# Two-layer trunk: windowed attention, spatial gating and gated feed-forward

A Trainium2 kernel in Tile, and a series of changes to it. Each change is traced through the code, then its result is given.

Two layers run attention over 128 keys, a spatial gating unit and a gated feed-forward; each big product is split into high and low `F32R` parts, and paired products use a Strassen-like scheme with heads P1, P5, P6, P2, P7, P4. `entries` lists the weight pieces of the big products: `Stream` loads them on the sync queue, splits them on ScalarE and VectorE and forms sums in place, a few entries ahead of the TensorE matmuls. Side work is queued with `after(n, fn)` and runs n ticks later; a tick follows each full entry or two single-bank entries. TensorE keeps the order of the code through `manual_schedule`, while Tile orders everything else by dependencies and slots. Activations share 25 `s4` slots, short-lived tiles five `t2` slots, and PSUM is divided among `acc`, `tr` and `at`.

## The inputs

The reference program's inputs, by name, type and shape:

~~~text
x: float32 [1, 256, 2048]
mix_norm: float32 [2, 2048]
w_in: float32 [2, 2048, 7680]
q_norm: float32 [2, 64]
k_norm: float32 [2, 64]
sinks: float32 [2, 16]
sgu_ln_g: float32 [2, 1024]
sgu_ln_b: float32 [2, 1024]
w_spatial: float32 [2, 8, 128, 128]
b_spatial: float32 [2, 8, 128]
w_attn_branch: float32 [2, 1024, 2048]
w_sgu_branch: float32 [2, 1024, 2048]
w_out: float32 [2, 2048, 2048]
ffn_norm: float32 [2, 2048]
w_gate: float32 [2, 2048, 5632]
w_up: float32 [2, 2048, 5632]
w_down: float32 [2, 5632, 2048]
~~~

## The kernel

This version passes the check below.

~~~python
from contextlib import ExitStack
import concourse.bass as bass
import concourse.tile as tile
from concourse import mybir
from concourse.masks import make_identity
from concourse._compat import with_exitstack
F32 = mybir.dt.float32
F32R = mybir.dt.float32r
AF = mybir.ActivationFunctionType
ALU = mybir.AluOpType
AX = mybir.AxisListType
P = 128
NT = 2
S = P * NT
D = 2048
DEPTH = 2
HD = 64
NQ = 16
NKV = 4
QW = NQ * HD
KVW = NKV * HD
G = 8
SW = G * P
FF = 5632
CW = 512
NCH = D // CW
EPS = 1e-6
B = 32
W_LOAD = 7
ROUNDS = ((0, 4), (4, 8), (8, 11))
WINO = 0
WINO_NORM = 7, 8, 10, 11, 12, 13
WINO_IN = 6, 7, 8, 12, 13, 14
WINO_FIRST = 6, 7, 8, 9, 10, 11
WINO_MIX = 6, 7, 9, 10, 11, 13
WINO_HID = 7, 8, 17, 18, 19, 20
W_SPLIT = 4
W_SUM = 6
W_FIRST, N_FIRST = 3, 10
N_WARM = 8
TT = 1
K_TURN = 7
Q_TURN = 7
W_TURN = 7
V_LATE = 0, 10
SCORES = (15, 19, 23, 27), (31, 36, 41, 46)
LOAD_BY = (1, 3, 4, 4)
FIRST_PART = [[(("kv", 0),), (("q", 0),)] + early + [(("v", 0),), (("v", 1),), (("gate", 1), ("u", 0)), (("u", 1), ("gate", 2)),
                                                  (("gate", 3), ("gate", 4))]
              for early in ([(("q", 1),), (("gate", 0),)], [(("q", 1), ("gate", 0))])]
GELU_A = 0.044715
GELU_C = 0.7978845608028654
@with_exitstack
def hybrid_trunk(ctx: ExitStack, tc: tile.TileContext, x, mix_norm, w_in, q_norm, k_norm, sinks,
                 sgu_ln_g, sgu_ln_b, w_spatial, b_spatial, w_attn_branch, w_sgu_branch, w_out,
                 ffn_norm, w_gate, w_up, w_down, cosine, sine, out):
    nc = tc.nc
    const = ctx.enter_context(tc.tile_pool(name="const", bufs=1))
    lay = ctx.enter_context(tc.tile_pool(name="lay", bufs=1))
    big = ctx.enter_context(tc.tile_pool(name="big", bufs=25))
    wraw = ctx.enter_context(tc.tile_pool(name="wraw", bufs=5))
    wsp = ctx.enter_context(tc.tile_pool(name="wsp", bufs=4))
    tmp = ctx.enter_context(tc.tile_pool(name="tmp", bufs=5))
    turned = ctx.enter_context(tc.tile_pool(name="turned", bufs=TT))
    small = ctx.enter_context(tc.tile_pool(name="small", bufs=4))
    ps_acc = ctx.enter_context(tc.tile_pool(name="ps_acc", bufs=4, space=bass.MemoryType.PSUM))
    ps_tr = ctx.enter_context(tc.tile_pool(name="ps_tr", bufs=2, space=bass.MemoryType.PSUM))
    ps_at = ctx.enter_context(tc.tile_pool(name="ps_at", bufs=2, space=bass.MemoryType.PSUM))
    names = [0]
    def nm(s):
        names[0] += 1
        return f"{s}_{names[0]}"
    def slot(shape, dt=F32, name="s"):
        return big.tile(shape, dt, tag="s4", name=nm(name))
    def temp(shape=(P, CW), name="t"):
        return tmp.tile(list(shape), F32, tag="t2", name=nm(name))
    def tiny(n, name, bufs=None):
        return small.tile([P, n], F32, tag=f"{name}{n}", name=nm(name), bufs=bufs)
    def cols_of(w_ap, n):
        return [w_ap[:, j * CW:(j + 1) * CW] for j in range(n)]
    O_KV, O_U, O_V, O_GATE = QW, QW + 2 * KVW, QW + 2 * KVW + SW, QW + 2 * KVW + 2 * SW
    NF = FF // CW
    class Plan:
        def __init__(self, key, head, body):
            self.key, self.head, self.body = key, head, body
            self.left = len(head) + len(body)
            self.paired = bool(head)
            self.opened, self.acc, self.calls = set(), {}, None
            for e in head + body:
                e["plan"] = self
            for e in body:
                if e["tag"] == "G":
                    self.last_g = e
    raw_no = [0]
    def load_of(w, h, tag="raw"):
        raw_no[0] += 1
        return raw_no[0], w, h, tag
    def half(w, h, tag):
        ld = load_of(w, h)
        return dict(tag=tag, h=h, loads=[ld], src=ld[0])
    def single(key, w):
        return Plan(key, [], [half(w, h, "X") for h in range(w.shape[0] // (2 * P))])
    def rows_of(raw, w, h):
        if w.shape[0] != QW or not any(w is a for a in by_heads):
            return [(raw, w[2 * h * P:2 * (h + 1) * P, :].rearrange("(k p) n -> p k n", p=P))]
        rows = w.rearrange("(c a k d) n -> c a d k n", c=2, a=2, d=HD)
        k = 2 * (h % 2)
        return [(raw[a * HD:(a + 1) * HD], rows[h // 2, a, :, k:k + 2]) for a in range(2)]
    def pair(key, wa, wb, by_unit=False):
        h1, h2 = 2 * WINO, 2 * WINO + 1
        l11, l12, l21, l22 = (load_of(w, h, t) for w, h, t in ((wa, h1, "k11"), (wb, h1, "k12"), (wa, h2, "k21"),
                                                              (wb, h2, "k22")))
        k11, k12, k21, k22 = l11[0], l12[0], l21[0], l22[0]
        rest = [h for h in range(wa.shape[0] // (2 * P)) if h // 2 != WINO]
        g, u = [half(wa, h, "G") for h in rest], [half(wb, h, "U") for h in rest]
        head = [dict(tag="P1", loads=[l11, l12], src=k11),
                dict(tag="P5", loads=[], sums=[(k11, k12, k11)], src=k11),
                dict(tag="P2", loads=[l21, l22], src=k21),
                dict(tag="P6", loads=[], sums=[(k11, k22, k11)], src=k11),
                dict(tag="P7", loads=[], sums=[(k12, k22, k12)], src=k12),
                dict(tag="P4", loads=[], sums=[(k21, k21, k11)], src=k21)]
        p3 = dict(tag="P3", loads=[], src=k22)
        body = g[:2] + [g[2], p3] + g[3:] + u
        g[1]["then"] = "open"
        if by_unit:
            body = g[:2] + [p3] + u[:2]
            g[0]["then"] = g[1].pop("then")
            for i in range(2, len(rest), 2):
                body += g[i:i + 2] + u[i:i + 2]
        return Plan(key, head, body)
    plans, by_heads = [], []
    for l in range(DEPTH):
        wl = w_in[l]
        def of_in(kind, c):
            o = {"kv": O_KV, "q": 0, "v": O_V, "u": O_U, "gate": O_GATE}[kind] + c * CW
            return wl[:, o:o + CW]
        for f in FIRST_PART[l]:
            plans.append((single if len(f) == 1 else pair)(("in", l), *(of_in(*c) for c in f)))
        by_heads += cols_of(w_attn_branch[l], NCH)
        plans += [single(("att", l), w) for w in by_heads[-NCH:]]
        sgu = [single(("sgu", l), w_sgu_branch[l, :, j * CW:(j + 1) * CW]) for j in range(NCH)]
        plans += [sgu[0], pair(("in", l), of_in("gate", 5), of_in("gate", 6)), sgu[1], sgu[2],
                  single(("in", l), of_in("gate", 7)), sgu[3]]
        c_ = cols_of(w_out[l], NCH)
        plans += [pair(("mix", l), c_[j], c_[j + 1]) for j in range(0, NCH, 2)]
        for r, (f0, f1) in enumerate(ROUNDS):
            for f in range(f0, f1):
                plans.append(pair(("ffn", l), w_gate[l, :, f * CW:(f + 1) * CW], w_up[l, :, f * CW:(f + 1) * CW], f == 0))
            c_ = cols_of(w_down[l, f0 * CW:f1 * CW, :], NCH)
            plans += [pair(("hid", l, r), c_[j], c_[j + 1], j == 0) for j in range(0, NCH, 2)]
    entries = []
    for p in plans:
        if p.head:
            h, n = p.head, min(6, len(ahead.body))
            t = [entries.pop() for _ in range(n)][::-1]
            if n == 6:
                order = [t[0], h[0], t[1], h[1], t[2], t[3], h[3], h[2], t[4], h[4], t[5], h[5]]
            else:
                order = [h[0], t[0], h[1], t[1], h[3], h[2], t[2], h[4], t[3], h[5]]
            ahead_of = order[order.index(h[3]) - 1]
            ahead_of["loads"] = ahead_of["loads"] + h[2].pop("loads")
            h[2]["loads"] = []
            entries += order
        entries += p.body
        ahead = p
    class Stream:
        def __init__(self):
            self.raws, self.parts = {}, []
            self.asked = self.summed = self.at = 0
        def load(self, upto):
            while self.asked < min(upto, len(entries)):
                for key, w, h, tag in entries[self.asked]["loads"]:
                    raw = wraw.tile([P, 2, CW], F32, tag=tag, name=nm("raw"), bufs=None if tag == "raw" else 1)
                    for dst, src in rows_of(raw, w, h):
                        if self.raws:
                            self.loaded = nc.sync.dma_start(dst, src)
                        else:
                            for i in range(2):
                                self.loaded = nc.sync.dma_start(dst[:, i:i + 1], src[:, i:i + 1])
                    self.raws[key] = raw
                self.asked += 1
        def add(self, upto):
            while self.summed < min(upto, len(entries)):
                for d, x, y in entries[self.summed].get("sums", ()):
                    with tc.issue_after(self.last.ins):
                        self.last = nc.vector.tensor_tensor(out=self.raws[d], in0=self.raws[x], in1=self.raws[y],
                                                            op=ALU.subtract)
                self.summed += 1
        def split(self, upto):
            while len(self.parts) < min(upto, len(entries)):
                e = entries[len(self.parts)]
                raw = self.raws[e["src"]]
                hi = wsp.tile([P, 2, CW], F32R, tag="hi", name=nm("whi"))
                lo = wsp.tile([P, 2, CW], F32R, tag="lo", name=nm("wlo"))
                one = len(self.parts) < 2
                for i in ([slice(0, 1), slice(1, 2)] if one else [slice(0, 2)]):
                    nc.scalar.activation(hi[:, i, :], raw[:, i, :], AF.Copy)
                    self.last = nc.vector.tensor_tensor(out=lo[:, i, :], in0=raw[:, i, :], in1=hi[:, i, :].bitcast(F32),
                                            op=ALU.subtract)
                self.parts.append((hi, lo))
        def next(self):
            self.load(self.at + W_LOAD)
            self.split(self.at + (W_FIRST if self.at < N_FIRST else W_SPLIT))
            self.add(self.at + W_SUM)
            self.at += 1
            return self.parts[self.at - 1]
    stream = Stream()
    steps = []
    slot_no = [0]
    def after(n, fn):
        steps.append((slot_no[0] + n, fn))
    def tick():
        slot_no[0] += 1
        due = [s for s in steps if s[0] <= slot_no[0]]
        steps[:] = [s for s in steps if s[0] > slot_no[0]]
        for _, fn in sorted(due, key=lambda s: s[0]):
            with tc.issue_after(stream.last.ins):
                fn()
    xs = const.tile([P, NT, D], F32, name="xs")
    for c in range(NCH):
        for t in range(NT):
            nc.sync.dma_start(xs[:, t, c * CW:(c + 1) * CW],
                              x[0, t * P:(t + 1) * P, c * CW:(c + 1) * CW])
        stream.load(LOAD_BY[c])
    first_rows = temp((16, P), "first_rows")
    nc.scalar.dma_start(first_rows, mix_norm[0].rearrange("(k p) -> k p", p=P))
    ident = const.tile([P, P], F32, name="ident")
    make_identity(nc, ident)
    warm = temp((P, P), "warm")
    nc.vector.memset(warm, 0.0)
    table = const.tile([P, 1], F32, name="table")
    nc.scalar.activation(table, warm[:, :1], AF.Copy)
    pw_ = ps_at.tile([P, P], F32, tag="at", name="pwarm")
    for i in range(N_WARM):
        nc.tensor.matmul(pw_, warm, warm, start=True, stop=True)
    pf = ps_at.tile([P, CW], F32, tag="at", name="pf")
    nc.tensor.transpose(pf[:, :16], first_rows, ident[:16, :16])
    first_cols = const.tile([P, 16], F32, name="first_cols")
    nc.vector.tensor_copy(first_cols, pf[:, :16])
    neg_half = const.tile([P, 24], F32, name="neg_half")
    nc.gpsimd.memset(neg_half, -0.5)
    def bcast(dst, row):
        nc.gpsimd.dma_start(dst, row.unsqueeze(0).to_broadcast([P, row.shape[0]]))
    def rsqrt(dst, src, n):
        nc.gpsimd.tensor_tensor(out=dst, in0=src, in1=neg_half[:, :n], op=ALU.pow)
    units_at = {}
    turn_of = [0]
    debt, odd = [0], [False]
    def block(units, h, t):
        k, tt = 2 * (h % 2), slice(t * P, (t + 1) * P)
        return units[h // 2][0][:, k:k + 2, tt], units[h // 2][1][:, k:k + 2, tt]
    def banks(p, which):
        if which not in p.acc:
            other = p.paired and p.key[0] != "in" and which == "a"
            if other or p.key[0] == "in":
                odd[0] = other and not odd[0]
            pool, tag = (ps_at, "at") if other and odd[0] else (ps_acc, "acc")
            p.acc[which] = [pool.tile([P, CW], F32, tag=tag, name=nm("acc")) for _ in range(NT)]
        return p.acc[which]
    def add_product(p, ps, u, w, low_first=False):
        (uh, ul), (hi, lo) = u, w
        first = id(ps) not in p.opened
        p.opened.add(id(ps))
        for kk in range(2):
            a, b = uh[:, kk, :], ul[:, kk, :]
            for n, part in enumerate((lo, hi) if low_first else (hi, lo)):
                nc.tensor.matmul(ps, a, part[:, kk, :], start=first and kk + n == 0, stop=False, skip_group_check=True)
            nc.tensor.matmul(ps, b, hi[:, kk, :], start=False, stop=kk == 1, skip_group_check=True)
    def step():
        e = entries[stream.at]
        p, tag = e["plan"], e["tag"]
        units = units_at[p.key]
        w = stream.next()
        if tag in "XGU":
            ps = banks(p, "b" if tag == "U" else "a")
            todo = [(ps[t], block(units, e["h"], t)) for t in range(NT)]
        else:
            sh, sl = units[WINO][2:]
            which, t, form = {"P1": ("a", 1, (0, 0)), "P2": ("a", 0, (1, 0)), "P6": ("a", 1, 1), "P7": ("a", 1, 2),
                              "P4": ("a", 1, (1, 1)), "P5": ("a", 0, 0), "P3": ("b", 0, 3)}[tag]
            todo = [(banks(p, which)[t], (sh[:, form], sl[:, form]) if isinstance(form, int)
                     else block(units, 2 * WINO + form[0], form[1]))]
        for ps, u in todo:
            add_product(p, ps, u, w, tag in ("P4", "P7"))
        a, b = p.acc.get("a"), p.acc.get("b")
        if tag == "P5":
            p.kept = slot([P, 2, CW], name="kept")
            nc.scalar.activation(p.kept[:, 1, :], a[0], AF.Copy)
            nc.scalar.activation(a[0], a[1], AF.Copy)
        elif tag in ("P6", "P7"):
            nc.vector.tensor_tensor(out=p.kept[:, int(tag == "P7"), :], in0=a[1], in1=p.kept[:, 1, :], op=ALU.add)
        if "then" in e:
            for t, ps in enumerate(banks(p, "b")):
                nc.scalar.activation(ps, p.kept[:, t, :], AF.Copy)
                p.opened.add(id(ps))
        p.left -= 1
        if e is getattr(p, "last_g", None):
            p.calls[0](a)
        if p.left == 0 and p.paired:
            p.calls[1](b)
        debt[0] += len(todo)
        if debt[0] >= 2:
            debt[0] -= 2
            if p.left or p.paired:
                tick()
    def run(key):
        p = plans[turn_of[0]]
        turn_of[0] += 1
        assert p.key == key
        return p
    def product(key):
        p = run(key)
        while p.left:
            step()
        return p.acc["a"]
    def product_pair(key, on_a, on_b):
        p = run(key)
        p.calls = (on_a, on_b)
        while p.left:
            step()
    def turn(dst, src, queue):
        box = turned.tile([P, 4, 4, NT, B], F32, tag="box", name=nm("box"))
        iv = src.rearrange("p t (k j c) -> p t k j c", j=4, c=B)
        def blocks(t):
            nc.vector.transpose(box[:, :, :, t, :].rearrange("p j k r -> p k j r"), iv[:, t])
        def gather():
            for j in range(4):
                for i in range(4):
                    queue.dma_start(dst[j * B:(j + 1) * B, i], box[i * B:(i + 1) * B, j])
        blocks(0)
        after(1, lambda: (blocks(1), gather()))
    def transposed(units, c, src, cols=None, on_pe=False, wino=None, again=False, queue=None, late=0):
        uh, ul = units[c] if again else (slot([P, 4, S], F32R, "uh"), slot([P, 4, S], F32R, "ul"))
        def view(ap):
            return ap.rearrange("p k (t i r) -> p (k t) i r", t=NT, r=B)
        def parts(k0, n, src_t):
            if cols is None:
                h, l, s_ = view(uh[:, k0:k0 + n, :]), view(ul[:, k0:k0 + n, :]), src_t(0, n)
                nc.scalar.activation(h, s_, AF.Copy)
                nc.vector.tensor_tensor(out=l, in0=s_, in1=h.bitcast(F32), op=ALU.subtract)
                return
            for k in range(n):
                nc.scalar.activation(view(uh[:, k0 + k:k0 + k + 1, :]), src_t(k, 1), AF.Copy,
                                     scale=cols[:, k0 + k:k0 + k + 1])
            for k in range(n):
                h, l, s_ = view(uh[:, k0 + k:k0 + k + 1, :]), view(ul[:, k0 + k:k0 + k + 1, :]), src_t(k, 1)
                for t in range(NT):
                    nc.vector.scalar_tensor_tensor(out=l[:, t], in0=s_[:, t], scalar=cols[:, k0 + k:k0 + k + 1],
                                                   in1=h[:, t].bitcast(F32), op0=ALU.mult, op1=ALU.subtract)
        if on_pe:
            for b in range(2):
                pt = ps_tr.tile([P, 2, S], F32, tag="tr", name=nm("pt"))
                for kk in range(2):
                    k = 2 * b + kk
                    for t in range(NT):
                        nc.tensor.transpose(pt[:, kk, t * P:(t + 1) * P], src[:, t, k * P:(k + 1) * P], ident)
                parts(2 * b, 2, lambda k, step, pt=pt: view(pt[:, k:k + step, :]))
            units[c] = (uh, ul)
            return
        tt = slot([P, 4, 4, NT, B], name="tt")
        turn(tt, src, queue or nc.gpsimd)
        def blocks_of(k0):
            return lambda k, step: tt[:, :, k0 + k:k0 + k + step].rearrange("p i k t r -> p (k t) i r")
        if not wino:
            def done():
                parts(2, 2, blocks_of(2))
                units[c] = (uh, ul)
            after(6 + late, lambda: parts(0, 2, blocks_of(0)))
            after(7 + late, done)
            return
        flat = {}
        def scaled(k0):
            if k0 == 0:
                flat["a"] = slot([P, 4, S], name="flat")
            for k in range(k0, k0 + 2):
                nc.scalar.activation(view(flat["a"][:, k:k + 1, :]), blocks_of(k)(0, 1), AF.Copy,
                                     scale=1.0 if cols is None else cols[:, k:k + 1])
        def split_(h, l, f):
            nc.scalar.activation(h, f, AF.Copy)
            nc.vector.tensor_tensor(out=l, in0=f, in1=h.bitcast(F32), op=ALU.subtract)
        def whole():
            if not again:
                split_(uh, ul, flat["a"])
                units[c] = (uh, ul)
        def sums(n):
            if n == 0:
                flat["s"] = slot([P, 4, 2, P], name="sums")
            ss = flat["s"]
            a11, a12, a21, a22 = (flat["a"][:, 2 * k:2 * k + 2, t * P:(t + 1) * P] for t in range(NT) for k in range(2))
            for o, x0, x1, op in ((0, a21, a22, ALU.add), (1, ss[:, 0], a11, ALU.subtract),
                                  (2, a11, a21, ALU.subtract), (3, a12, ss[:, 1], ALU.subtract))[2 * n:2 * n + 2]:
                nc.vector.tensor_tensor(out=ss[:, o], in0=x0, in1=x1, op=op)
        def finished():
            sh = slot([P, 4, 2, P], F32R, "sh")
            sl = slot([P, 4, 2, P], F32R, "sl")
            split_(sh, sl, flat["s"])
            units[c] = (uh, ul, sh, sl)
        for n, fn in zip(wino, (lambda: scaled(0), lambda: scaled(2), whole,
                                lambda: sums(0), lambda: sums(1), finished)):
            after(n, fn)
    class Norm:
        def __init__(self, cols, soon=False):
            self.cols, self.soon = cols, soon
            self.ss = [tiny(NCH, f"ss{t}", 2) for t in range(NT)]
            self.units = [None] * NCH
        def squares(self, c):
            for t in range(NT):
                junk = temp(name="junk")
                nc.scalar.activation(junk, xs[:, t, c * CW:(c + 1) * CW], AF.Square,
                                     accum_out=self.ss[t][:, c:c + 1])
        def unit(self, c, on_pe=False, again=False):
            transposed(self.units, c, xs[:, :, c * CW:(c + 1) * CW], cols=self.cols[:, 4 * c:4 * c + 4],
                       on_pe=on_pe, again=again,
                       wino=None if c != WINO or on_pe else WINO_FIRST if again else WINO_IN if self.soon else
                       WINO_NORM)
        def finish(self):
            self.r, self.rh, self.rr = [], [], []
            for t in range(NT):
                v = tiny(1, f"var{t}", 2)
                nc.vector.tensor_reduce(out=v, in_=self.ss[t], axis=AX.X, op=ALU.add)
                nc.vector.tensor_scalar(out=v, in0=v, scalar1=1.0 / D, scalar2=EPS, op0=ALU.mult, op1=ALU.add)
                r_ = tiny(1, f"rstd{t}", 2)
                rsqrt(r_, v, 1)
                rh = tiny(1, f"rhalf{t}", 2)
                nc.vector.tensor_scalar(out=rh, in0=r_, scalar1=0.5, scalar2=None, op0=ALU.mult)
                rr = tiny(1, f"rr{t}", 2)
                nc.vector.tensor_tensor(out=rr, in0=r_, in1=rh, op=ALU.mult)
                self.r.append(r_)
                self.rh.append(rh)
                self.rr.append(rr)
    norm = Norm(first_cols)
    units_at["in", 0] = norm.units
    norm.unit(0, True)
    stream.split(W_FIRST)
    after(1, lambda: norm.unit(1, True))
    after(3, lambda: norm.unit(2, True))
    after(5, lambda: norm.unit(3, True))
    for c in range(NCH):
        after(3 + c, lambda c=c: norm.squares(c))
    after(7, lambda: norm.finish())
    after(10, lambda: norm.unit(WINO, again=True))
    mask = const.tile([P, P], F32, name="mask")
    nc.gpsimd.memset(mask, 0.0)
    nc.gpsimd.affine_select(mask, mask, pattern=[[-1, P]], base=0, channel_multiplier=1,
                            compare_op=ALU.is_ge, fill=-1e30)
    causal = const.tile([P, P], F32, name="causal")
    nc.gpsimd.memset(causal, 1.0)
    nc.gpsimd.affine_select(causal, causal, pattern=[[1, P]], base=0, channel_multiplier=-1, compare_op=ALU.is_ge, fill=0.0)
    cs = const.tile([P, NT, HD // 2], F32, name="cs")
    sn = const.tile([P, NT, HD // 2], F32, name="sn")
    nc.gpsimd.dma_start(cs, cosine.rearrange("(t p) h -> p t h", p=P))
    nc.gpsimd.dma_start(sn, sine.rearrange("(t p) h -> p t h", p=P))
    NB = DEPTH * D // P
    NV = 2 * NB + DEPTH * G
    vrows = const.tile([NV, P], F32, name="vrows")
    nc.gpsimd.dma_start(vrows[:NB, :], mix_norm.rearrange("l (k p) -> (l k) p", p=P))
    nc.gpsimd.dma_start(vrows[NB:2 * NB, :], ffn_norm.rearrange("l (k p) -> (l k) p", p=P))
    nc.gpsimd.dma_start(vrows[2 * NB:, :], b_spatial.rearrange("l g i -> (l g) i"))
    vcols = const.tile([P, NV], F32, name="vcols")
    def mix_cols(l):
        return vcols[:, l * 16:(l + 1) * 16]
    def ffn_cols(l):
        return vcols[:, NB + l * 16:NB + (l + 1) * 16]
    def columns():
        pv = ps_tr.tile([P, CW], F32, tag="tr", name="pv")
        nc.tensor.transpose(pv[:, :NV], vrows, ident[:NV, :NV])
        nc.vector.tensor_copy(vcols, pv[:, :NV])
    after(11, columns)
    H2 = HD // 2
    class Layer:
        def __init__(self, l):
            self.l = l
            self.wr = [None] * 2
            self.gn = lay.tile([P, 2, HD], F32, tag="gn", name=f"gn{l}")
            bcast(self.gn[:, 0, :], q_norm[l])
            bcast(self.gn[:, 1, :], k_norm[l])
            self.snk = lay.tile([P, NQ], F32, tag="snk", name=f"snk{l}")
            bcast(self.snk, sinks[l])
        def fetch(self, i):
            l = self.l
            with tc.issue_after(stream.loaded.ins):
                if i < 2:
                    self.wr[i] = wr_ = temp((P, 4, P), "wsraw")
                    nc.sync.dma_start(wr_, w_spatial[l, 4 * i:4 * i + 4].rearrange("g i j -> i g j"))
                    nc.gpsimd.affine_select(wr_, wr_, pattern=[[0, 4], [-1, P]], base=0, channel_multiplier=1,
                                            compare_op=ALU.is_ge, fill=0.0)
                    return
                dst = slot([P, SW], name="ln")
                nc.sync.dma_start(dst, (sgu_ln_g, sgu_ln_b)[i - 2][l].unsqueeze(0).to_broadcast([P, SW]))
                if i == 2:
                    self.lng = dst
                else:
                    self.lnb = dst
        def tables(self, i):
            l, gn = self.l, self.gn
            if i == 0:
                self.signs()
            ca = lay.tile([P, NT, 2, H2], F32, tag=f"ca{i}", name=f"ca{l}_{i}")
            sa = lay.tile([P, NT, 2, H2], F32, tag=f"sa{i}", name=f"sa{l}_{i}")
            for t in range(NT):
                for hf in range(2):
                    g_same = gn[:, i, hf * H2:(hf + 1) * H2]
                    g_other = gn[:, i, (1 - hf) * H2:(2 - hf) * H2]
                    nc.vector.tensor_tensor(out=ca[:, t, hf, :], in0=cs[:, t, :], in1=g_same, op=ALU.mult)
                    nc.vector.scalar_tensor_tensor(out=sa[:, t, hf, :], in0=sn[:, t, :],
                                                   scalar=-1.0 if hf == 0 else 1.0, in1=g_other,
                                                   op0=ALU.mult, op1=ALU.mult)
            self.rope.append((ca, sa))
        def signs(self):
            l, gn = self.l, self.gn
            self.nsnk = lay.tile([P, NQ], F32, tag="nsnk", name=f"nsnk{l}")
            nc.vector.tensor_scalar(out=self.nsnk, in0=self.snk, scalar1=-1.0, scalar2=None, op0=ALU.mult)
            nc.vector.tensor_scalar(out=gn[:, 0, :], in0=gn[:, 0, :], scalar1=HD ** -0.5, scalar2=None, op0=ALU.mult)
            self.rope = []
        def spatial(self):
            self.wsT = slot([P, G, P], name="wsT")
            for b in range(2):
                pw = ps_tr.tile([P, 4, P], F32, tag="tr", name=nm("pw"))
                for g in range(4):
                    nc.tensor.transpose(pw[:, g, :], self.wr[b][:, g, :], ident)
                nc.vector.tensor_copy(self.wsT[:, 4 * b:4 * b + 4, :], pw)
    layer = [None] * DEPTH
    def prepare(l):
        layer[l] = pl = Layer(l)
        after(5, lambda: pl.tables(0))
        after(6, lambda: pl.tables(1))
    def fetch_large(pl):
        for n, i in ((13, 2), (17, 3), (21, 0), (25, 1)):
            after(n, lambda i=i: pl.fetch(i))
        after(34, pl.spatial)
    class Attention:
        def __init__(self, pl):
            self.pl = pl
            self.qT = [None] * 2
            self.attT = [None] * 2
            self.pT, self.out = {}, {}
        def rotate(self, src, n, rope, outs):
            ca, sa = rope
            v3 = src.rearrange("p t (n d) -> p t n d", d=HD)
            sq = slot([P, NT, n, HD], name="sq")
            rq = tiny(NT * n, "rq")
            def norms():
                nc.scalar.activation(sq.rearrange("p t n d -> p t (n d)"), src, AF.Square)
                ssq = tiny(NT * n, "ssq")
                nc.vector.tensor_reduce(out=ssq, in_=sq.rearrange("p t n d -> p (t n) d"), axis=AX.X, op=ALU.add)
                nc.vector.tensor_scalar(out=ssq, in0=ssq, scalar1=1.0 / HD, scalar2=EPS, op0=ALU.mult, op1=ALU.add)
                rsqrt(rq, ssq, NT * n)
            def scaled():
                nc.vector.tensor_tensor(
                    out=v3, in0=v3, op=ALU.mult,
                    in1=rq.rearrange("p (t n) -> p t n", n=n).unsqueeze(3).to_broadcast([P, NT, n, HD]))
            def swapped():
                for hf in range(2):
                    nc.vector.tensor_tensor(
                        out=sq[:, :, :, hf * H2:(hf + 1) * H2], in0=v3[:, :, :, (1 - hf) * H2:(2 - hf) * H2],
                        in1=sa[:, :, hf, :].unsqueeze(2).to_broadcast([P, NT, n, H2]), op=ALU.mult)
            def straight():
                nc.vector.tensor_tensor(
                    out=v3, in0=v3, op=ALU.mult,
                    in1=ca.rearrange("p t a h -> p t (a h)").unsqueeze(2).to_broadcast([P, NT, n, HD]))
            def joined():
                for o in (outs or [v3]):
                    nc.vector.tensor_tensor(out=o, in0=v3, in1=sq, op=ALU.add)
            for i, step in enumerate((norms, scaled, swapped, straight, joined)):
                after(1 + i, step)
        def keys(self, kv):
            self.kv = kv
            kd = slot([P, NT, NKV, 2, HD], name="kd")
            self.rotate(kv[:, :, :KVW], NKV, self.pl.rope[1], [kd[:, :, :, j, :] for j in range(2)])
            self.kT = slot([P, 4, NKV, NT, B], name="kT")
            after(K_TURN, lambda: turn(self.kT, kd.rearrange("p t n a d -> p t (n a d)"), nc.sync))
            after(K_TURN, lambda: nc.vector.tensor_tensor(out=kv[:, 0, :KVW], in0=kv[:, 1, KVW:], in1=kv[:, 0, KVW:],
                                                          op=ALU.subtract))
        def queries(self, c, q):
            self.rotate(q, NQ // 2, self.pl.rope[0], None)
            self.qT[c] = slot([P, 4, S], name="qT")
            self.attT[c] = None
            after(Q_TURN, lambda: self.turn_queries(c, q))
            for t in range(NT):
                for i in range(2):
                    after(SCORES[c][2 * t + i], lambda t=t, g=2 * c + i: self.scores(t, g))
                after(SCORES[c][2 * t + 1] + W_TURN + 3, lambda t=t: self.values(t, c))
        def turn_queries(self, c, q):
            tt = slot([P, 4, 4, NT, B], name="tt")
            def ordered(k):
                nc.scalar.activation(self.qT[c][:, k:k + 2].rearrange("p k (t i r) -> p (k t) i r", t=NT, r=B),
                                     tt[:, :, k:k + 2].rearrange("p i k t r -> p (k t) i r"), AF.Copy)
            turn(tt, q, nc.sync)
            after(5, lambda: ordered(0))
            after(6, lambda: ordered(2))
        def scores(self, t, g):
            nk = P * (t + 1)
            snk, nsnk = self.pl.snk, self.pl.nsnk
            pr4 = temp((P, 4, P), "pr")
            pr = pr4.rearrange("p (i j) k -> p i j k", j=2)
            for j in range(2):
                pscore = ps_at.tile([P, 2, S], F32, tag="at", name=nm("psc"))
                for i in range(2):
                    pair = 2 * g + i
                    nc.tensor.matmul(pscore[:, i, :nk],
                                     self.qT[pair // 4][j * HD:(j + 1) * HD, pair % 4, t * P:(t + 1) * P],
                                     self.kT[j * HD:(j + 1) * HD, :, g, :t + 1, :].rearrange("p i t r -> p t i r"),
                                     start=True, stop=True)
                mk = mask.unsqueeze(1).to_broadcast([P, 2, P])
                if t == 0:
                    nc.vector.tensor_tensor(out=pr[:, :, j, :], in0=pscore[:, :, :P], in1=mk, op=ALU.add)
                else:
                    nc.scalar.activation(pr[:, :, j, :], pscore[:, :, P:], AF.Copy)
                    nc.vector.copy_predicated(pr[:, :, j, :], mk.bitcast(mybir.dt.uint32), pscore[:, :, :P])
            mx = tiny(4, "mx")
            nc.vector.tensor_reduce(out=mx, in_=pr4, axis=AX.X, op=ALU.max)
            nm_ = tiny(4, "negm")
            nc.vector.scalar_tensor_tensor(out=nm_, in0=mx, scalar=-1.0, in1=nsnk[:, 4 * g:4 * g + 4],
                                           op0=ALU.mult, op1=ALU.min)
            es = tiny(4, "es")
            nc.vector.tensor_tensor(out=es, in0=nm_, in1=snk[:, 4 * g:4 * g + 4], op=ALU.add)
            nc.scalar.activation(es, es, AF.Exp)
            den = tiny(4, "den")
            for h in range(4):
                nc.scalar.activation(pr4[:, h, :], pr4[:, h, :], AF.Exp, bias=nm_[:, h:h + 1],
                                     accum_out=den[:, h:h + 1])
            nc.vector.tensor_tensor(out=den, in0=den, in1=es, op=ALU.add)
            rd = tiny(4, "rd")
            nc.vector.reciprocal(out=rd, in_=den)
            after(4, lambda: nc.vector.tensor_tensor(out=pr4, in0=pr4, in1=rd.unsqueeze(2).to_broadcast([P, 4, P]),
                                                     op=ALU.mult))
            after(W_TURN, lambda: self.weights(t, g, pr4))
        def weights(self, t, g, pr4):
            if g % 2 == 0:
                self.pT[t, g // 2] = [slot([P, 2, 4, P], name="pT") for _ in range(t + 1)]
            pT = self.pT[t, g // 2]
            pt = ps_tr.tile([P, 4, P], F32, tag="tr", name=nm("ppt"))
            for h in range(4):
                nc.tensor.transpose(pt[:, h, :], pr4[:, h, :], ident)
            nc.scalar.activation(pT[0][:, g % 2], pt, AF.Copy)
            if t == 1:
                nc.vector.tensor_tensor(out=pT[1][:, g % 2], in0=pt, in1=causal.unsqueeze(1).to_broadcast([P, 4, P]),
                                        op=ALU.mult)
        def values(self, t, c):
            if t == 0:
                self.out[c] = slot([P, 4, S], F32R, "uh"), slot([P, 4, S], F32R, "ul")
            units = self.out[c]
            po = ps_at.tile([P, 4, P], F32, tag="at", name=nm("po"))
            pT = self.pT[t, c]
            for k in range(t + 1):
                for a in range(2):
                    v = (1 - k) * KVW + (2 * c + a) * HD
                    nc.tensor.matmul(po[a * HD:(a + 1) * HD], self.kv[:, 0, v:v + HD], pT[k][:, a],
                                     start=k == 0, stop=k == t)
            uh, ul = (x[:, :, t * P:(t + 1) * P] for x in units)
            nc.scalar.activation(uh, po, AF.Copy)
            nc.vector.tensor_tensor(out=ul, in0=po, in1=uh.bitcast(F32), op=ALU.subtract)
            if t == NT - 1:
                self.attT[c] = units
    class Spatial:
        def __init__(self, pl, nrm):
            self.pl, self.nrm = pl, nrm
            self.vt, self.sguT = [None] * 2, [None] * 2
        def half(self, ps, name):
            dst = slot([P, NT, CW], name=name)
            for t in range(NT):
                nc.scalar.activation(dst[:, t, :], ps[t], AF.Copy, scale=self.nrm.rh[t])
            return dst
        def gelu(self, dst, t):
            xh = dst[:, t, :]
            sq = temp(name="sq")
            nc.scalar.activation(sq, xh, AF.Square, scale=2.0)
            nc.vector.scalar_tensor_tensor(out=sq, in0=sq, scalar=1.0 / GELU_A, in1=xh,
                                           op0=ALU.add, op1=ALU.mult)
            nc.scalar.activation(sq, sq, AF.Tanh, scale=2.0 * GELU_C * GELU_A)
            nc.vector.scalar_tensor_tensor(out=xh, in0=sq, scalar=1.0, in1=xh, op0=ALU.add, op1=ALU.mult)
        def v(self, c, ps):
            self.vt[c] = vt = self.half(ps, "v")
            for t in range(NT):
                after(V_LATE[c] + 1 + t, lambda t=t: self.gelu(vt, t))
                after(V_LATE[c] + 4 + 3 * t, lambda t=t: self.center(c, t))
        def center(self, c, t):
            vt = self.vt[c]
            st = tiny(4 * 6, "bst")
            mv = tiny(4 * 2, "mv")
            for g in range(4):
                nc.vector.bn_stats(out=st[:, 6 * g:6 * g + 6], in_=vt[:, t, g * P:(g + 1) * P])
                nc.vector.bn_aggr(out=mv[:, 2 * g:2 * g + 2], in_=st[:, 6 * g:6 * g + 6])
            mv2 = mv.rearrange("p (g a) -> p g a", a=2)
            ve = tiny(4, "ve")
            nc.vector.tensor_scalar(out=ve, in0=mv2[:, :, 1], scalar1=EPS, scalar2=None, op0=ALU.add)
            rv = tiny(4, "rv")
            rsqrt(rv, ve, 4)
            after(1, lambda: self.scaled(c, t, mv, rv))
        def scaled(self, c, t, mv, rv):
            vt = self.vt[c]
            for g in range(4):
                nc.vector.tensor_scalar(out=vt[:, t, g * P:(g + 1) * P], in0=vt[:, t, g * P:(g + 1) * P],
                                        scalar1=mv[:, 2 * g:2 * g + 1], scalar2=rv[:, g:g + 1],
                                        op0=ALU.subtract, op1=ALU.mult)
            after(1, lambda: self.shifted(c, t))
        def shifted(self, c, t):
            vt = self.vt[c]
            sl = slice(c * CW, (c + 1) * CW)
            nc.vector.tensor_tensor(out=vt[:, t, :], in0=vt[:, t, :], in1=self.pl.lng[:, sl], op=ALU.mult)
            nc.vector.tensor_tensor(out=vt[:, t, :], in0=vt[:, t, :], in1=self.pl.lnb[:, sl], op=ALU.add)
        def u(self, c, ps):
            ut = self.half(ps, "u")
            for t in range(NT):
                after(1 + t, lambda t=t: self.gelu(ut, t))
            for b in range(2):
                after(12 + 3 * b, lambda b=b: self.mix(c, b, ut))
            after(18 + 6 * c, lambda: transposed(self.sguT, c, ut, queue=nc.sync))
        def mix(self, c, b, ut):
            pg = ps_at.tile([P, 2, NT, P], F32, tag="at", name=nm("psg"))
            for i in range(2):
                g = 4 * c + 2 * b + i
                o = (2 * b + i) * P
                nc.tensor.matmul(pg[:, i], self.pl.wsT[:, g, :], self.vt[c][:, :, o:o + P], start=True, stop=True)
            for i in range(2):
                g = 4 * c + 2 * b + i
                o = (2 * b + i) * P
                u = ut[:, :, o:o + P]
                bc = 2 * NB + G * self.pl.l + g
                nc.vector.scalar_tensor_tensor(out=u, in0=pg[:, i], scalar=vcols[:, bc:bc + 1], in1=u,
                                               op0=ALU.add, op1=ALU.mult)
    def residual(key, nxt=None, scale=1.0, store=False):
        def chunk(j, sums):
            for t in range(NT):
                n = 2 if store and j == NCH - 1 else 1
                w = CW // n
                for i in range(n):
                    sl = slice(j * CW + i * w, j * CW + (i + 1) * w)
                    nc.vector.scalar_tensor_tensor(out=xs[:, t, sl], in0=sums[t][:, i * w:(i + 1) * w], scalar=scale,
                                                   in1=xs[:, t, sl], op0=ALU.mult, op1=ALU.add)
                    if store:
                        eng = nc.sync if i == 0 else nc.scalar
                        eng.dma_start(out[0, t * P:(t + 1) * P, sl], xs[:, t, sl])
            if nxt is not None:
                after(3 if j == NCH - 1 and not nxt.soon else 2, lambda: nxt.unit(j, j == NCH - 1 or j > 0 and nxt.soon))
                after(3, lambda: nxt.squares(j))
                if j == NCH - 1:
                    after(4, lambda: nxt.finish())
        for j in range(0, NCH, 2):
            product_pair(key, lambda sums: chunk(j, sums), lambda sums: chunk(j + 1, sums))
        return nxt
    prepare(0)
    for l in range(DEPTH):
        gates = {}
        att, spa = Attention(layer[l]), Spatial(layer[l], norm)
        units_at["att", l], units_at["sgu", l] = att.attT, spa.sguT
        fetch_large(layer[l])
        def taken(kind, c):
            def by(ps):
                if kind in ("v", "u"):
                    (spa.v if kind == "v" else spa.u)(c, ps)
                    return
                dst = slot([P, NT, CW], name=kind)
                for t in range(NT):
                    nc.scalar.activation(dst[:, t, :], ps[t], AF.Tanh if kind == "gate" else AF.Copy,
                                         scale=(norm.rh if kind == "gate" else norm.r)[t])
                if kind == "gate":
                    gates[c] = dst
                else:
                    att.keys(dst) if kind == "kv" else att.queries(c, dst)
            return by
        def projected(*chunks):
            if len(chunks) == 2:
                product_pair(("in", l), taken(*chunks[0]), taken(*chunks[1]))
            else:
                taken(*chunks[0])(product(("in", l)))
                tick()
        for chunks in FIRST_PART[l]:
            projected(*chunks)
        for j in range(NCH):
            ps = product(("att", l))
            ga = gates[j]
            for t in range(NT):
                nc.vector.scalar_tensor_tensor(out=ga[:, t, :], in0=ga[:, t, :], scalar=1.0, in1=ps[t],
                                               op0=ALU.add, op1=ALU.mult)
            tick()
        mT = units_at["mix", l] = [None] * NCH
        nxt = Norm(ffn_cols(l))
        units_at["ffn", l] = nxt.units
        for j in range(NCH):
            if j == 1:
                projected(("gate", 5), ("gate", 6))
            if j == 3:
                projected(("gate", 7))
            ps = product(("sgu", l))
            ga, gb = gates[j], gates[NCH + j]
            for t in range(NT):
                nc.vector.scalar_tensor_tensor(out=gb[:, t, :], in0=gb[:, t, :], scalar=1.0, in1=ps[t],
                                               op0=ALU.add, op1=ALU.mult)
                nc.vector.tensor_tensor(out=ga[:, t, :], in0=ga[:, t, :], in1=gb[:, t, :], op=ALU.add)
            after(2 + (j == NCH - 1), lambda j=j, ga=ga: transposed(mT, j, ga, on_pe=j == NCH - 1,
                                                                   wino=WINO_MIX if j == WINO else None,
                                                                   late=3 if j == NCH - 2 else 0))
            tick()
        norm = residual(("mix", l), nxt, scale=0.5)
        if l + 1 < DEPTH:
            after(28, lambda: prepare(l + 1))
        def hidden(hT, c):
            hid = slot([P, NT, CW], name="hid")
            def on_gate(g):
                for t in range(NT):
                    th = hid[:, t, :]
                    nc.scalar.activation(th, g[t], AF.Tanh, scale=norm.rh[t])
                    nc.vector.scalar_tensor_tensor(out=th, in0=th, scalar=1.0, in1=g[t], op0=ALU.add, op1=ALU.mult)
            def on_up(up):
                for t in range(NT):
                    nc.vector.scalar_tensor_tensor(out=hid[:, t, :], in0=up[t], scalar=norm.rr[t], in1=hid[:, t, :],
                                                   op0=ALU.mult, op1=ALU.mult)
                pe = c == len(hT) - 1
                after(3 if pe else 2, lambda: transposed(hT, c, hid, on_pe=pe, wino=WINO_HID if c == WINO else None))
            product_pair(("ffn", l), on_gate, on_up)
        for r, (f0, f1) in enumerate(ROUNDS):
            hT = units_at["hid", l, r] = [None] * (f1 - f0)
            for f in range(f0, f1):
                hidden(hT, f - f0)
            if f1 < NF:
                residual(("hid", l, r))
            elif l + 1 < DEPTH:
                norm = Norm(mix_cols(l + 1), True)
                units_at["in", l + 1] = norm.units
                residual(("hid", l, r), norm)
            else:
                residual(("hid", l, r), store=True)
_INS = ['x', 'mix_norm', 'w_in', 'q_norm', 'k_norm', 'sinks', 'sgu_ln_g', 'sgu_ln_b', 'w_spatial', 'b_spatial',
        'w_attn_branch', 'w_sgu_branch', 'w_out', 'ffn_norm', 'w_gate', 'w_up', 'w_down']
_OUTS = [((1, S, D), 'float32')]
def kernel(**inputs):
    import numpy as _np
    import concourse.bacc as _bacc
    import concourse.tile as _tile
    from concourse import mybir as _mybir
    from concourse.bass_utils import run_bass_kernel_spmd as _run
    nc = _bacc.Bacc("TRN2", target_bir_lowering=False, num_devices=1)
    arrays, args = {}, []
    def give(name, a):
        arrays[f"in_{name}_dram"] = a
        args.append(nc.dram_tensor(f"in_{name}_dram", a.shape, _mybir.dt.from_np(a.dtype), kind="ExternalInput").ap())
    for name in _INS:
        give(name, _np.ascontiguousarray(inputs[name]))
    pos = _np.arange(S, dtype=_np.float32)
    freq = _np.power(_np.float32(10000.0), -_np.arange(0, HD, 2, dtype=_np.float32) / _np.float32(HD)).astype(_np.float32)
    ang = pos[:, None] * freq[None, :]
    give("cosine", _np.cos(ang).astype(_np.float32))
    give("sine", _np.sin(ang).astype(_np.float32))
    for i, (shape, dtype) in enumerate(_OUTS):
        dt = _mybir.dt.from_np(_np.dtype(dtype))
        args.append(nc.dram_tensor(f"out_{i}_dram", shape, dt, kind="ExternalOutput").ap())
    with _tile.TileContext(nc, schedule_with_timeline_sim=True) as tc, tc.manual_schedule(engines={_mybir.EngineType.PE}):
        hybrid_trunk(tc, *args)
    r = _run(nc, [arrays], core_ids=[0])
    return r.results[0]["out_0_dram"]
~~~

## The check

Each version is built for the chip and then run in the instruction-level simulator with its race detector on. The run must end, and the outputs must be finite and agree with the reference within bounds. A version can fail by a data race (a PSUM bank conflict among them), a semaphore race, a deadlock, NaN or inf, wrong values, a read of memory that it has not written, or a refusal by the build. The simulator fills memory that was never written with NaN and refuses most reads of bytes that still belong to an earlier tile. Tile gives a tile its slot at its first write; tiles of one tag take their slots in the order in which the code first writes them, while other ready work may be reordered; a deadlock over slots is found when the kernel is built.

## Change 1, to the kernel above

~~~diff
--- before.py
+++ after.py
@@ -41,9 +41,9 @@
 TT = 1
 K_TURN = 7
 Q_TURN = 7
-W_TURN = 7
-V_LATE = 0, 10
-SCORES = (15, 19, 23, 27), (31, 36, 41, 46)
+Q_FIRST = 17
+Q_STEP = 5
+W_TURN = 9
 LOAD_BY = (1, 3, 4, 4)
 FIRST_PART = [[(("kv", 0),), (("q", 0),)] + early + [(("v", 0),), (("v", 1),), (("gate", 1), ("u", 0)), (("u", 1), ("gate", 2)),
                                                   (("gate", 3), ("gate", 4))]
@@ -154,13 +154,9 @@
             h, n = p.head, min(6, len(ahead.body))
             t = [entries.pop() for _ in range(n)][::-1]
             if n == 6:
-                order = [t[0], h[0], t[1], h[1], t[2], t[3], h[3], h[2], t[4], h[4], t[5], h[5]]
+                entries += [t[0], h[0], t[1], h[1], t[2], t[3], h[2], h[3], t[4], h[4], t[5], h[5]]
             else:
-                order = [h[0], t[0], h[1], t[1], h[3], h[2], t[2], h[4], t[3], h[5]]
-            ahead_of = order[order.index(h[3]) - 1]
-            ahead_of["loads"] = ahead_of["loads"] + h[2].pop("loads")
-            h[2]["loads"] = []
-            entries += order
+                entries += [h[0], t[0], h[1], t[1], h[2], h[3], t[2], h[4], t[3], h[5]]
         entries += p.body
         ahead = p
     class Stream:
@@ -527,13 +523,13 @@
     def fetch_large(pl):
         for n, i in ((13, 2), (17, 3), (21, 0), (25, 1)):
             after(n, lambda i=i: pl.fetch(i))
-        after(34, pl.spatial)
+        after(40, pl.spatial)
     class Attention:
         def __init__(self, pl):
             self.pl = pl
             self.qT = [None] * 2
             self.attT = [None] * 2
-            self.pT, self.out = {}, {}
+            self.pr, self.pT = {}, {}
         def rotate(self, src, n, rope, outs):
             ca, sa = rope
             v3 = src.rearrange("p t (n d) -> p t n d", d=HD)
@@ -575,11 +571,14 @@
             self.rotate(q, NQ // 2, self.pl.rope[0], None)
             self.qT[c] = slot([P, 4, S], name="qT")
             self.attT[c] = None
+            units = slot([P, 4, S], F32R, "uh"), slot([P, 4, S], F32R, "ul")
             after(Q_TURN, lambda: self.turn_queries(c, q))
-            for t in range(NT):
-                for i in range(2):
-                    after(SCORES[c][2 * t + i], lambda t=t, g=2 * c + i: self.scores(t, g))
-                after(SCORES[c][2 * t + 1] + W_TURN + 3, lambda t=t: self.values(t, c))
+            n = Q_FIRST + (4 * Q_STEP - 8) * c
+            for t in range(NT):
+                for g in (2 * c, 2 * c + 1):
+                    after(n, lambda t=t, g=g: self.scores(t, g))
+                    n += Q_STEP
+                after(n - Q_STEP + W_TURN + 3, lambda t=t: self.values(t, c, units))
         def turn_queries(self, c, q):
             tt = slot([P, 4, 4, NT, B], name="tt")
             def ordered(k):
@@ -636,10 +635,7 @@
             if t == 1:
                 nc.vector.tensor_tensor(out=pT[1][:, g % 2], in0=pt, in1=causal.unsqueeze(1).to_broadcast([P, 4, P]),
                                         op=ALU.mult)
-        def values(self, t, c):
-            if t == 0:
-                self.out[c] = slot([P, 4, S], F32R, "uh"), slot([P, 4, S], F32R, "ul")
-            units = self.out[c]
+        def values(self, t, c, units):
             po = ps_at.tile([P, 4, P], F32, tag="at", name=nm("po"))
             pT = self.pT[t, c]
             for k in range(t + 1):
@@ -672,8 +668,8 @@
         def v(self, c, ps):
             self.vt[c] = vt = self.half(ps, "v")
             for t in range(NT):
-                after(V_LATE[c] + 1 + t, lambda t=t: self.gelu(vt, t))
-                after(V_LATE[c] + 4 + 3 * t, lambda t=t: self.center(c, t))
+                after(1 + t, lambda t=t: self.gelu(vt, t))
+                after(4 + 3 * t, lambda t=t: self.center(c, t))
         def center(self, c, t):
             vt = self.vt[c]
             st = tiny(4 * 6, "bst")
~~~

This change spaces the score steps by `Q_FIRST` and `Q_STEP`, raises `W_TURN` to 9, moves `pl.spatial` to 40, drops `V_LATE`, creates the attention `units` in `queries`, and puts P2 before P6. Two things are to be checked: whether the five `t2` slots suffice while `pr` and `wsraw` tiles live longer, and whether each in-place `sums` result follows the last read of the `raw` it overwrites.

Ticks count from `fetch_large`. `pl.fetch` fills the two `wsraw` at 21 and 25; `pl.spatial` reads them at 40. A `pr` lives 9 ticks, from `scores` to `weights`. `queries` for `q` 0 runs at 15 in layer 0 and at 18 in layer 1, so its `scores` stand at 32, 37, 42, 47 and at 35, 40, 45, 50. Through tick 40 two `wsraw` and two `pr` are live; the first `gelu`, run in that tick behind `spatial`, adds `sq` as the fifth. Later at most three `pr` overlap, so five slots suffice. In `s4`, P5 of the pair `gate` 3, `gate` 4 in layer 1 finds 24 live tiles, as in the kernel above, and `kept` is the 25th; `gate` 2 then takes the slot of `v` 0.

`next` calls `load`, `split`, then `add`. With `W_SPLIT = 4` and `W_SUM = 6`, the sum of entry i follows the splits up to i-2. P1, P5, P2, P6, P7, P4 stand at 1, 3, 6, 7, 9, 11, or at 0, 2, 4, 5, 7, 9 in the short order. P5 overwrites `k11` after P1's split, P6 after P5's; P4 overwrites `k21` after P2's. `k12`, overwritten by P7, was read by P5's earlier sum. Tile holds each write behind those reads.

Verdict: it passes the check.

Result: the version passed the check.

## Change 2, to the kernel above

~~~diff
--- before.py
+++ after.py
@@ -41,7 +41,7 @@
 TT = 1
 K_TURN = 7
 Q_TURN = 7
-W_TURN = 7
+W_TURN = 9
 V_LATE = 0, 10
 SCORES = (15, 19, 23, 27), (31, 36, 41, 46)
 LOAD_BY = (1, 3, 4, 4)
@@ -527,13 +527,13 @@
     def fetch_large(pl):
         for n, i in ((13, 2), (17, 3), (21, 0), (25, 1)):
             after(n, lambda i=i: pl.fetch(i))
-        after(34, pl.spatial)
+        after(40, pl.spatial)
     class Attention:
         def __init__(self, pl):
             self.pl = pl
             self.qT = [None] * 2
             self.attT = [None] * 2
-            self.pT, self.out = {}, {}
+            self.pr, self.pT, self.out = {}, {}, {}
         def rotate(self, src, n, rope, outs):
             ca, sa = rope
             v3 = src.rearrange("p t (n d) -> p t n d", d=HD)
@@ -591,7 +591,9 @@
         def scores(self, t, g):
             nk = P * (t + 1)
             snk, nsnk = self.pl.snk, self.pl.nsnk
-            pr4 = temp((P, 4, P), "pr")
+            if g % 2 == 0:
+                self.pr[t, g // 2] = slot([P, 2, 4, P], name="pr")
+            pr4 = self.pr[t, g // 2][:, g % 2]
             pr = pr4.rearrange("p (i j) k -> p i j k", j=2)
             for j in range(2):
                 pscore = ps_at.tile([P, 2, S], F32, tag="at", name=nm("psc"))
~~~

This change raises `W_TURN` to 9, moves `pl.spatial` from 34 to 40, and places the probabilities of two groups in one `s4` tile instead of a `t2` tile per group. Two things are to be checked: whether the 25 `s4` slots can be granted in first-write order without a cyclic wait, and whether `wsT` is written before `mix` reads it.

`weights` now last reads a `pr` that sits in `s4`, 9 ticks after the second `scores`. Ticks count from layer 1's `queries` call for `q` 1. In the pair `u` 1, `gate` 2, U1 closes tick 50, the next pair's P5 51, U2 52, U3 53, P6 and P2 54, U4 55. At P5 the live tiles are ten norm units with `sh` and `sl`, `kv`, two `gate`, two `u`, two `v`, `wsT`, four attention units, one `pr` and two `pT`: 25.

P5's `p.kept` is the 26th, so `nc.scalar.activation(p.kept[:, 1, :], a[0], AF.Copy)` waits. `nc.scalar.activation(a[0], a[1], AF.Copy)` overwrites its source and stays behind it; P6 writes `a[1]` behind that. TensorE keeps code order. Behind P6 stand `weights` for `pr` (46 + 9 = 55), `mix` for `v` 0 (55) and `values` for `pT` and `kv` (58); later products and `mix` calls hold the rest. No slot is released.

`wsT` is written by `spatial` at layer tick 40, ahead of the first `mix` at 77. The circle over `s4` remains, a deadlock.

Verdict: it deadlocks.

Result: the version deadlocked.

~~~text
DeadlockException: Deadlock detected!
Tile raw_2546_13219 (needed by I-13220, InstDMACopy from kernel.py::176) is waiting for a slot of tag 'k21' of pool 'wraw' (bufs=1); all of that tag's slots are held by raw_2393_12396.
Tile raw_2547_13221 (needed by I-13222, InstDMACopy from kernel.py::176) is waiting for a slot of tag 'k22' of pool 'wraw' (bufs=1); all of that tag's slots are held by raw_2394_12398.
[cut]
~~~

## Change 3, to the kernel above

~~~diff
--- before.py
+++ after.py
@@ -154,13 +154,9 @@
             h, n = p.head, min(6, len(ahead.body))
             t = [entries.pop() for _ in range(n)][::-1]
             if n == 6:
-                order = [t[0], h[0], t[1], h[1], t[2], t[3], h[3], h[2], t[4], h[4], t[5], h[5]]
+                entries += [t[0], h[0], t[1], h[1], t[2], t[3], h[2], h[3], t[4], h[4], t[5], h[5]]
             else:
-                order = [h[0], t[0], h[1], t[1], h[3], h[2], t[2], h[4], t[3], h[5]]
-            ahead_of = order[order.index(h[3]) - 1]
-            ahead_of["loads"] = ahead_of["loads"] + h[2].pop("loads")
-            h[2]["loads"] = []
-            entries += order
+                entries += [h[0], t[0], h[1], t[1], h[2], h[3], t[2], h[4], t[3], h[5]]
         entries += p.body
         ahead = p
     class Stream:
@@ -527,7 +523,7 @@
     def fetch_large(pl):
         for n, i in ((13, 2), (17, 3), (21, 0), (25, 1)):
             after(n, lambda i=i: pl.fetch(i))
-        after(34, pl.spatial)
+        after(40, pl.spatial)
     class Attention:
         def __init__(self, pl):
             self.pl = pl
~~~

This change puts P2 before P6 in the merged entry order, leaves the `k21` and `k22` loads with P2, and moves `pl.spatial` from 34 to 40. Two things are to be checked: whether `k22` is loaded and `k11` already split for P5 when the P6 sum overwrites `k11`, and whether the five `t2` slots suffice while both `wsraw` tiles are held until the later `spatial`.

`next` calls `load(self.at + W_LOAD)`, `split`, then `add(self.at + W_SUM)`. The sum of entry i is therefore issued after the loads up to i+1 and the splits up to i-2. In the twelve-entry order P5, P2 and P6 stand at 3, 6 and 7: P6's sum follows the loads up to 8 and the splits up to 5. In the ten-entry order they stand at 2, 4 and 5, with loads up to 6 and splits up to 3. `k22` is loaded and P5's split of `k11` issued, and Tile makes the sum wait for both. P2 adds into `a[0]`, P6 into `a[1]`, so their exchange mixes no banks.

Ticks count from `fetch_large`. The `wsraw` tiles live from 21 and 25 to 40. `scores` for `q` 0 stand at 30, 34, 38, 42 in layer 0 and at 33, 37, 41, 45 in layer 1, and `weights` ends each `pr` after 7 ticks. Two `pr` overlap, which makes four tiles. The first `gelu` runs in tick 40 behind `spatial`, and its `sq` is the fifth.

Verdict: it passes the check.

Result: the version passed the check.

## Change 4, to the kernel above

~~~diff
--- before.py
+++ after.py
@@ -41,7 +41,7 @@
 TT = 1
 K_TURN = 7
 Q_TURN = 7
-W_TURN = 7
+W_TURN = 9
 V_LATE = 0, 10
 SCORES = (15, 19, 23, 27), (31, 36, 41, 46)
 LOAD_BY = (1, 3, 4, 4)
@@ -527,13 +527,13 @@
     def fetch_large(pl):
         for n, i in ((13, 2), (17, 3), (21, 0), (25, 1)):
             after(n, lambda i=i: pl.fetch(i))
-        after(34, pl.spatial)
+        after(40, pl.spatial)
     class Attention:
         def __init__(self, pl):
             self.pl = pl
             self.qT = [None] * 2
             self.attT = [None] * 2
-            self.pT, self.out = {}, {}
+            self.pr, self.pT = {}, {}
         def rotate(self, src, n, rope, outs):
             ca, sa = rope
             v3 = src.rearrange("p t (n d) -> p t n d", d=HD)
@@ -575,11 +575,12 @@
             self.rotate(q, NQ // 2, self.pl.rope[0], None)
             self.qT[c] = slot([P, 4, S], name="qT")
             self.attT[c] = None
+            units = slot([P, 4, S], F32R, "uh"), slot([P, 4, S], F32R, "ul")
             after(Q_TURN, lambda: self.turn_queries(c, q))
             for t in range(NT):
                 for i in range(2):
                     after(SCORES[c][2 * t + i], lambda t=t, g=2 * c + i: self.scores(t, g))
-                after(SCORES[c][2 * t + 1] + W_TURN + 3, lambda t=t: self.values(t, c))
+                after(SCORES[c][2 * t + 1] + W_TURN + 3, lambda t=t: self.values(t, c, units))
         def turn_queries(self, c, q):
             tt = slot([P, 4, 4, NT, B], name="tt")
             def ordered(k):
@@ -636,10 +637,7 @@
             if t == 1:
                 nc.vector.tensor_tensor(out=pT[1][:, g % 2], in0=pt, in1=causal.unsqueeze(1).to_broadcast([P, 4, P]),
                                         op=ALU.mult)
-        def values(self, t, c):
-            if t == 0:
-                self.out[c] = slot([P, 4, S], F32R, "uh"), slot([P, 4, S], F32R, "ul")
-            units = self.out[c]
+        def values(self, t, c, units):
             po = ps_at.tile([P, 4, P], F32, tag="at", name=nm("po"))
             pT = self.pT[t, c]
             for k in range(t + 1):
~~~

This change raises `W_TURN` to 9, moves `pl.spatial` from 34 to 40, and creates the attention output `units` in `queries` rather than in `values`. Two things are to be checked: whether the `s4` slots of `uh` and `ul` are taken at a point in first-write order that permits progress, and whether the five `t2` slots cover the longer-lived `pr` and `wsraw` tiles.

`queries` calls `slot` for `units`, but its code writes neither tile. Their first writes are `nc.scalar.activation(uh, po, AF.Copy)` and the subtraction below it, in `values` with `t` 0. For `c` 1 that is 36 + 9 + 3 = 48 ticks after `queries`. The next tight point in layer 1 is P5 of the pair `gate` 3, `gate` 4, after tick 50. Live then are ten norm units, `kv`, two `gate`, two `u`, two `v`, `wsT`, four attention units and two `pT`: 24. `kept` is the 25th. `gate` 2, after tick 55, takes the slot of `v` 0, last read by the `mix` of tick 55. Nothing waits on later work.

Ticks from `fetch_large`: `wsraw` lives from 21 and 25 to `spatial` at 40. In layer 0 `scores` stand at 30, 34, 38, 42 and `weights` at 39, 43, 47, 51. Tick 38 holds two `wsraw` and three `pr`, exactly five. Tick 39 frees one; in tick 40 `spatial` precedes the first `gelu`. Layer 1, at 33, 37, 41, 45, has two `pr` up to tick 40, and `sq` is the fifth.

Verdict: it passes the check.

Result: the version passed the check.

## Change 5, to the kernel above

~~~diff
--- before.py
+++ after.py
@@ -527,13 +527,13 @@
     def fetch_large(pl):
         for n, i in ((13, 2), (17, 3), (21, 0), (25, 1)):
             after(n, lambda i=i: pl.fetch(i))
-        after(34, pl.spatial)
+        after(40, pl.spatial)
     class Attention:
         def __init__(self, pl):
             self.pl = pl
             self.qT = [None] * 2
             self.attT = [None] * 2
-            self.pT, self.out = {}, {}
+            self.pr, self.pT, self.out = {}, {}, {}
         def rotate(self, src, n, rope, outs):
             ca, sa = rope
             v3 = src.rearrange("p t (n d) -> p t n d", d=HD)
@@ -591,7 +591,9 @@
         def scores(self, t, g):
             nk = P * (t + 1)
             snk, nsnk = self.pl.snk, self.pl.nsnk
-            pr4 = temp((P, 4, P), "pr")
+            if g % 2 == 0:
+                self.pr[t, g // 2] = slot([P, 2, 4, P], name="pr")
+            pr4 = self.pr[t, g // 2][:, g % 2]
             pr = pr4.rearrange("p (i j) k -> p i j k", j=2)
             for j in range(2):
                 pscore = ps_at.tile([P, 2, S], F32, tag="at", name=nm("psc"))
~~~

This change moves `pl.spatial` from 34 to 40 and stores the probabilities of two groups in one `s4` tile from `slot` instead of a `t2` tile per group. Two things are to be checked: whether each `pr` tile can get one of the 25 `s4` slots without waiting on work ordered behind it, and whether `spatial` writes `wsT` before `mix` uses it.

Ticks count from layer 1's `queries` call for `q` 1. After tick 38 the slots hold ten norm units, `kv`, two `gate`, two `v`, `lng`, `lnb`, `wsT`, two attention units, `qT`, `kT`, `kept`, one `pr` and one `pT`: 25. `u` 0 at 40 and the last `pr` at 41 wait. `shifted(1, 1)` at 43 frees `lng` and `lnb` on VectorE, before P3 (45) needs the banks that `u` 0 empties.

At P5 of the pair `gate` 3, `gate` 4, after tick 50, 25 are live again and `kept` waits. The last reader of `pr` is `weights` at 46 + 7 = 53, the tick of U3. P6, the first TensorE work that needs the copies behind `kept`, comes after U3. The transposes run, free `pr`, and `kept` proceeds.

`spatial` at layer tick 40 copies into `wsT`. In both layers `u` 0 is evacuated at layer tick 65 and `after(12 + 3 * b, ...)` puts its first `mix` at 77. The matmul is written after the copy, and Tile makes it wait.

Verdict: it passes the check.

Result: the version passed the check.

## Change 6, on top of change 1

~~~diff
--- before.py
+++ after.py
@@ -154,9 +154,13 @@
             h, n = p.head, min(6, len(ahead.body))
             t = [entries.pop() for _ in range(n)][::-1]
             if n == 6:
-                entries += [t[0], h[0], t[1], h[1], t[2], t[3], h[2], h[3], t[4], h[4], t[5], h[5]]
+                order = [t[0], h[0], t[1], h[1], t[2], t[3], h[3], h[2], t[4], h[4], t[5], h[5]]
             else:
-                entries += [h[0], t[0], h[1], t[1], h[2], h[3], t[2], h[4], t[3], h[5]]
+                order = [h[0], t[0], h[1], t[1], h[3], h[2], t[2], h[4], t[3], h[5]]
+            ahead_of = order[order.index(h[3]) - 1]
+            ahead_of["loads"] = ahead_of["loads"] + h[2].pop("loads")
+            h[2]["loads"] = []
+            entries += order
         entries += p.body
         ahead = p
     class Stream:
@@ -590,7 +594,9 @@
         def scores(self, t, g):
             nk = P * (t + 1)
             snk, nsnk = self.pl.snk, self.pl.nsnk
-            pr4 = temp((P, 4, P), "pr")
+            if g % 2 == 0:
+                self.pr[t, g // 2] = slot([P, 2, 4, P], name="pr")
+            pr4 = self.pr[t, g // 2][:, g % 2]
             pr = pr4.rearrange("p (i j) k -> p i j k", j=2)
             for j in range(2):
                 pscore = ps_at.tile([P, 2, S], F32, tag="at", name=nm("psc"))
~~~

This change puts P6 before P2 again, with P2's loads attached to the entry ahead of P6, and stores two groups' probabilities in one `s4` tile instead of two `t2` tiles. Two things are to be checked: whether `k22` is loaded before the P6 sum reads it, and whether the 25 `s4` slots admit the `pr` tiles in first-write order without a cyclic wait.

In the twelve-entry order P6 stands at 6 and `ahead_of` is `t[3]` at 5, which now carries the `k21` and `k22` loads; in the short order they stand at 4 and 3. `next` calls `load(self.at + W_LOAD)` before `add(self.at + W_SUM)`, so the sum of entry i follows the loads up to i+1. `k22` is requested first, and Tile makes the sum wait for its DMA.

Ticks count from layer 1's `queries` call for `q` 1. The `pr` of tick 29 and two `pT` bring the count to 25, so `gate` 1 after 31 waits; `shifted(1, 1)` at 33 frees `lng` and `lnb` on VectorE, before P1 needs those banks. The last `pr`, at 39, is the 24th. At P5 of the pair `gate` 3, `gate` 4, after 50, 25 are live and `kept` waits. `weights` reads that `pr` at 44 + 9 = 53, in the tick of U3, and P6, the first TensorE work behind `kept`, comes after U3. The transposes free the slot and no circle closes.

Verdict: it passes the check.

Result: the version passed the check.

## Change 7, on top of change 4

~~~diff
--- before.py
+++ after.py
@@ -592,7 +592,9 @@
         def scores(self, t, g):
             nk = P * (t + 1)
             snk, nsnk = self.pl.snk, self.pl.nsnk
-            pr4 = temp((P, 4, P), "pr")
+            if g % 2 == 0:
+                self.pr[t, g // 2] = slot([P, 2, 4, P], name="pr")
+            pr4 = self.pr[t, g // 2][:, g % 2]
             pr = pr4.rearrange("p (i j) k -> p i j k", j=2)
             for j in range(2):
                 pscore = ps_at.tile([P, 2, S], F32, tag="at", name=nm("psc"))
~~~

This change makes `scores` keep the probabilities of two neighbouring groups in the halves of one `s4` tile held in `self.pr`, in place of a `t2` tile per group. Two things are to be checked: whether the odd group's `scores` and both `weights` calls use the tile of their own `t` and `c`, and whether the 25 `s4` slots suffice in first-write order with `W_TURN` at 9.

`scores` creates `self.pr[t, g // 2]` under `if g % 2 == 0:`, and the even `g` of each `t` and `c` has the smaller entry of `SCORES`. The odd group finds that tile under the same key and takes half 1. `after(W_TURN, lambda: self.weights(t, g, pr4))` passes each half on, so both `weights` read their own data.

Ticks count from layer 1's `queries` call for `q` 1. P5 of the pair `gate` 3, `gate` 4 comes after tick 50. Live are ten norm units with `sh` and `sl`, `kv`, two `gate`, two `u`, two `v`, `wsT`, four attention units, two `pT` and the last `pr`: 25 of 25.

`p.kept` asks for a 26th, so the copy of `a[0]` waits, the copy of `a[1]` over `a[0]` waits for it, and P6, which writes `a[1]`, waits for that. P6 stands between ticks 53 and 54. TensorE keeps code order, and `weights` for `pr` (46 + 9 = 55), `mix` for `v` 0 (55), `values` for `pT` and `kv` (58) and later readers of the rest all stand behind P6. Each side waits for the other: deadlock.

Verdict: it deadlocks.

Result: the version deadlocked.

~~~text
DeadlockException: Deadlock detected!
Tile raw_2546_13219 (needed by I-13220, InstDMACopy from kernel.py::176) is waiting for a slot of tag 'k21' of pool 'wraw' (bufs=1); all of that tag's slots are held by raw_2395_12398.
Tile raw_2547_13221 (needed by I-13222, InstDMACopy from kernel.py::176) is waiting for a slot of tag 'k22' of pool 'wraw' (bufs=1); all of that tag's slots are held by raw_2396_12400.
[cut]
~~~
